# A change to a kernel

A Trainium2 kernel in Tile for eight cores. Each change is traced through the code before it is run; then its result is given, and at the end why.

## The inputs

From the reference program:

~~~python
D_MODEL = 1024
BATCH = 1
SEQ = 512
DEPTH = 1
D_RNN = D_MODEL
RNN_BLOCKS = 8
RNN_BLOCK_W = D_RNN // RNN_BLOCKS
CONV_RNN = 4
RG_LRU_C = 8.0
DIFF_HEADS = 4
DIFF_HEAD_DIM = 64
DIFF_QK = DIFF_HEADS * 2 * DIFF_HEAD_DIM
DIFF_WIDTH = DIFF_HEADS * 2 * DIFF_HEAD_DIM
FOX_HEADS = 8
FOX_HEAD_DIM = 64
FOX_WIDTH = FOX_HEADS * FOX_HEAD_DIM
N_BUCKETS = 32
MAX_EXACT = N_BUCKETS // 2
MAX_DISTANCE = 128
Q_BLOCK = 128
D_FF = ((8 * D_MODEL // 3 + 127) // 128) * 128
CONV_FFN = 3
N_BRANCH = 3
EPS = 1e-6
IN_WIDTHS = (D_RNN, D_RNN, DIFF_QK, DIFF_QK, DIFF_WIDTH, FOX_WIDTH, FOX_WIDTH, FOX_WIDTH, FOX_HEADS, N_BRANCH * D_MODEL)
N_IN = int(sum(IN_WIDTHS))
IN_SPLITS = tuple(int(v) for v in np.cumsum(IN_WIDTHS)[:-1])
kernel_name = "hybrid_rglru_diffattn_fox_gated_trunk"
~~~

The reference program's inputs, by name, type and shape, before any split over the cores:

~~~text
x: bfloat16 [1, 512, 1024]
norm1_g: bfloat16 [1, 1024]
w_in: bfloat16 [1, 1024, 8200]
rnn_conv_w: bfloat16 [1, 4, 1024]
rnn_conv_b: bfloat16 [1, 1024]
rg_w_r: bfloat16 [1, 8, 128, 128]
rg_b_r: bfloat16 [1, 1024]
rg_w_i: bfloat16 [1, 8, 128, 128]
rg_b_i: bfloat16 [1, 1024]
rg_a: bfloat16 [1, 1024]
diff_lq1: bfloat16 [1, 64]
diff_lk1: bfloat16 [1, 64]
diff_lq2: bfloat16 [1, 64]
diff_lk2: bfloat16 [1, 64]
diff_subln_g: bfloat16 [1, 128]
rel_bias: bfloat16 [32, 4]
fox_b_f: bfloat16 [1, 8]
gate_b: bfloat16 [1, 3, 1024]
w_br_rnn: bfloat16 [1, 1024, 1024]
w_br_diff: bfloat16 [1, 512, 1024]
w_br_fox: bfloat16 [1, 512, 1024]
w_out: bfloat16 [1, 1024, 1024]
norm2_g: bfloat16 [1, 1024]
ffn_up: bfloat16 [1, 1024, 5632]
ffn_conv_w: bfloat16 [1, 3, 5632]
ffn_conv_b: bfloat16 [1, 5632]
ffn_down: bfloat16 [1, 2816, 1024]
final_g: bfloat16 [1024]
~~~

## The kernel

This version passes the check below. Parts that the changes do not touch are left out, as marked.

~~~python
import math
import numpy as np
import ml_dtypes
import concourse.bass as bass
import concourse.tile as tile
from concourse import mybir
BF = mybir.dt.bfloat16
F32 = mybir.dt.float32
HF = mybir.dt.float16
A = mybir.AluOpType
AF = mybir.ActivationFunctionType
AX = mybir.AxisListType
C8 = ("core_a", "core_b", "hbm")
NEG = -1.0e30
def input_shard_spec():
    return {
        "rnn_conv_w": (None, None, C8),
        "rnn_conv_b": (None, C8),
        "rg_w_r": (None, C8, None, None),
        "rg_b_r": (None, C8),
        "rg_w_i": (None, C8, None, None),
        "rg_b_i": (None, C8),
# ... lines 23 to 34 left out
def _bucket(n):
    if n < 16:
        return n
    v = 16 + int(np.float32(np.log(np.float32(n) / np.float32(16.0))) / np.float32(math.log(8.0)) * np.float32(16.0))
    return min(v, 31)
def _consts():
    i = np.arange(128)
    ident = (i[:, None] == i[None, :]).astype(np.float32)
# ... lines 43 to 54 left out
def kernel(tc, ins, outs):
# ... lines 56 to 61 left out
    u_d = nc.dram_tensor("u_scratch", [1, 768], BF)
    NH = 2
    W = 512 // NH
    TH = 4 // NH
    LAM0 = 0.8 - 0.6 * math.exp(0.0)
    ROWS = [(0, 128), (128, 128), (256, 96)]
    with tc.sbuf_pool(name="const", bufs=1) as cp, tc.sbuf_pool(name="wts", bufs=1) as wp, \
# ... lines 69 to 71 left out
        x_t = [ap_.tile([128, 1024], BF, name=f"x_t{t}", tag=f"row{t}") for t in range(4)]
        xs = ins["x"][0].rearrange("(t p) c -> p t c", p=128)
        cpk = cp.tile([128, 4, 128], BF, name="cpk")
# ... lines 75 to 77 left out
        g1row = cp.tile([8, 128], BF, name="g1row")
        nc.gpsimd.dma_start(out=g1row[:], in_=ins["norm1_g"][0].rearrange("(a b) -> a b", b=128))
        relc = cp.tile([33, 1], BF, name="relc")
        nc.vector.memset(relc[32:33, :], NEG)
        nc.scalar.dma_start(out=relc[0:32, :], in_=ins["rel_bias"])
        oh_sb = cp.tile([33, 768], BF, name="oh_sb")
        nc.scalar.dma_start(out=oh_sb[:], in_=oh_d[:, :])
        NP = 14
        prow = cp.tile([NP, 128], BF, name="prow")
# ... lines 87 to 96 left out
        BUFS = {"mm": 2, "s": 2, "t": 2, "o": 2}
        def psum(tag, shape=(128, 512), dt=F32):
            return pp.tile(list(shape), dt, name=tag, tag=tag, bufs=BUFS[tag])
        def mm_ps(shape=(128, 512)):
            return psum("mm", shape)
        yr_all = [rp.tile([128, 8, 256], HF, name=f"yr_all{c}") for c in range(2)]
        yd_all = [rp.tile([128, 8, 128], HF, name=f"yd_all{c}") for c in range(2)]
        yf_all = [rp.tile([64, 8, 256], HF, name=f"yf_all{c}") for c in range(2)]
        m_all = [rp.tile([128, 8, W], BF, name=f"m_all{c}") for c in range(NH)]
        x1_all = [rp.tile([128, 8, W], BF, name=f"x1_all{c}") for c in range(NH)]
        ss_all = [rp.tile([128, 8, TH], F32, name=f"ss_all{c}") for c in range(NH)]
        h_all = [[rp.tile([128, 8, W], BF, name=f"h_all{c}_{j}") for j in range(3)] for c in range(NH)]
        x2_all = [rp.tile([128, 8, TH * 130], BF, name=f"x2_all{c}") for c in range(NH)]
        shared = [*yr_all, *yd_all, *yf_all, *m_all, *x1_all, *ss_all, *[t for l in h_all for t in l], *x2_all]
        with tc.collective(replica_groups=[list(range(8))], shared_outs=[t[:] for t in shared], sems=NH * 10) as cc:
            sem_i = [0]
            def ag(dst, src, pat="R p f -> S p R f"):
                k = sem_i[0]
                sem_i[0] += 1
                inc = cc.remote_dma_broadcast_einops(dst, src, remote_sem=cc.sems[k], repeat=pat)
                cc.wait_inc(cc.sems[k], inc, acquire=[dst])
            ident, anti, maskn, tri = (cpk[:, i, :] for i in range(4))
            w_in = ins["w_in"][0]
            def wslice(dst, src, off, n):
                nc.sync.dma_start(out=dst, in_=src[:, bass.ds(off, n)].rearrange("(k p) c -> p k c", p=128))
            def wtile(name, n=128, tag=None):
                return wp.tile([128, 8, n], BF, name=name, tag=tag or name)
            ident16 = cp.tile([128, 128], HF, name="ident16")
            onesb = cp.tile([128, 128], BF, name="onesb")
            nc.vector.memset(onesb[:], 1.0)
            wz = ap_.tile([128, 512], BF, name="wz", tag="kT")
            nc.vector.memset(wz[:], 0.0)
            mhalf = cp.tile([128, 8], F32, name="mhalf")
            nc.vector.memset(mhalf[:], -0.5)
            onesf = cp.tile([128, 128], F32, name="onesf")
            nc.vector.memset(onesf[:], 1.0)
            ccol = ap_.tile([128, 4, 128], HF, name="ccol")
            nc.vector.memset(ccol[:], 0.0)
            qz = [ap_.tile([128, 256], HF, name=f"qz{c}") for c in range(2)]
            for c in range(2):
                nc.vector.memset(qz[c][:], 0.0)
            xp = ap_.tile([128, 515], HF, name="xp")
            nc.vector.memset(xp[:, 0:3], 0.0)
            qaug = ap_.tile([128, 512], HF, name="qaug")
            kaug = ap_.tile([128, 512], HF, name="kaug")
            nc.vector.memset(qaug[:], 0.0)
            nc.vector.tensor_copy(ident16[:], ident)
            ident16 = ident16[:]
            for i in range(11):
                wps = psum("o", (128, 512))
                nc.tensor.matmul(wps[:], lhsT=onesb[:], rhs=wz[:], start=True, stop=True)
            u_sb = cp.tile([1, 768], BF, name="u_sb")
            ups_u = []
            for lo, n in ((0, 512), (512, 256)):
                ups_ = psum("o", (1, n))
                nc.tensor.matmul(ups_[:], lhsT=relc[:], rhs=oh_sb[:, lo:lo + n], start=True, stop=True)
                ups_u.append((lo, n, ups_))
            for lo, n, ups_ in ups_u:
                nc.scalar.activation(u_sb[:, lo:lo + n], ups_[:], AF.Copy)
            w_xr, w_v, w_dk, w_dq, w_fqk, w_gr = wtile("w_xr"), wtile("w_v", 193), wtile("w_dk"), wtile("w_dq"), wtile("w_fqk"), wtile("w_gr")
            w_g = wp.tile([128, 8, 3, 128], BF, name="w_g")
            wslice(w_xr[:], w_in, pid * 128, 128)
            wr = wp.tile([128, 2, 128], BF, name="wr")
            nc.sync.dma_start(out=wr[:, 0, :], in_=ins["rg_w_r"][0, 0])
            nc.sync.dma_start(out=wr[:, 1, :], in_=ins["rg_w_i"][0, 0])
            wslice(w_dk[:], w_in, (pid // 2) * 128 + 2560, 128)
            nc.sync.dma_start(out=u_d[:, :], in_=u_sb[:])
            wslice(w_dq[:], w_in, (pid // 2) * 128 + 2048, 128)
            wslice(w_v[:, :, 0:128], w_in, (pid // 2) * 128 + 3072, 128)
            hank = cp.tile([128, 512], BF, name="hank")
# ... lines 167 to 170 left out
            bf_c = cp.tile([128, 1], BF, name="bf_c")
# ... lines 172 to 175 left out
            fprow = cp.tile([4, 2, 352], BF, name="fprow")
            nc.sync.dma_start(out=fprow[0:3], in_=ins["ffn_conv_w"][0].rearrange("j (g c) -> j g c", g=2)[:, :, bass.ds(pid * 352, 352)])
            nc.sync.dma_start(out=fprow[3:4], in_=ins["ffn_conv_b"].rearrange("j (g c) -> j g c", g=2)[:, :, bass.ds(pid * 352, 352)])
            for b in range(3):
                wslice(w_g[:, :, b, :], w_in, pid * 128 + (5128 + 1024 * b), 128)
            gps = psum("t", (128, 8), BF)
            nc.tensor.transpose(gps[:], g1row[:], ident[0:8, 0:8])
            g1 = cp.tile([128, 8], F32, name="g1")
            nc.vector.tensor_copy(g1[:], gps[:])
            ss = ap_.tile([128, 4], F32, name="ss")
            rstd = ap_.tile([128, 4], F32, name="rstd")
            diag = ap_.tile([128, 4, 128], HF, name="diag")
            hT = ap_.tile([128, 8, 512], HF, name="hT")
            for t in range(4):
                junk = ap_.tile([128, 1024], BF, name="junk", tag="av" if t % 2 == 0 else "a2")
                if t % 2 == 0:
                    nc.scalar.activation(junk[:], x_t[t][:], AF.Square, scale=1.0 / 32, accum_out=ss[:, t:t + 1])
                else:
                    nc.vector.scalar_tensor_tensor(junk[:], x_t[t][:], 1.0 / 1024, x_t[t][:], A.mult, A.mult, accum_out=ss[:, t:t + 1])
                    h2 = slice(t - 1, t + 1)
                    nc.vector.tensor_scalar(ss[:, h2], ss[:, h2], 1e-6, None, A.add)
                    nc.gpsimd.tensor_tensor(rstd[:, h2], ss[:, h2], mhalf[:, 0:2], A.pow)
            for t in range(4):
                nc.vector.tensor_scalar(diag[:, t, :], ident, rstd[:, t:t + 1], None, A.mult)
            for hh_ in range(2):
                for kp, tag in enumerate(("mm", "s", "mm", "s")):
                    ps = psum(tag, (128, 2, 256))
                    for k2 in range(2):
                        kd = kp * 2 + k2
                        for t2 in range(2):
                            t = 2 * hh_ + t2
                            nc.tensor.matmul(ps[:, k2, t2 * 128:(t2 + 1) * 128], lhsT=x_t[t][:, kd * 128:(kd + 1) * 128], rhs=diag[:, t, :], start=True, stop=True)
                    for k2 in range(2):
                        kd = kp * 2 + k2
# ... lines 210 to 214 left out
            lqk = cp.tile([128, 4, 64], BF, name="lqk")
            for i, n in enumerate(("diff_lq1", "diff_lk1", "diff_lq2", "diff_lk2")):
                nc.gpsimd.dma_start(out=lqk[:, i, :], in_=ins[n].to_broadcast([128, 64]))
            nc.gpsimd.memset(qaug[64:65, :], -1.0)
            nc.gpsimd.memset(qaug[96:97, :], -1.0)
            trif = cp.tile([128, 128], F32, name="trif")
            nc.gpsimd.tensor_copy(trif[:], tri)
            ups = [ap_.tile([128, 2, 514], HF, name=f"up{j}") for j in range(3)]
            for u in ups:
                nc.gpsimd.memset(u[:, :, 0:2], 0.0)
            hhz = [ap_.tile([128, W], BF, name=f"hhz{c}") for c in range(NH)]
            for c in range(NH):
                nc.gpsimd.memset(hhz[c][:], 0.0)
            def proj(w, ps, ks=range(8), rhs=None):
                for kd in ks:
                    nc.tensor.matmul(ps, lhsT=w[:, kd, :], rhs=(hT[:, kd, :] if rhs is None else rhs(kd)), start=(kd == 0), stop=(kd == 7))
            pps = psum("t", (128, NP), BF)
            nc.tensor.transpose(pps[:], prow[:], ident[0:NP, 0:NP])
            pc = cp.tile([128, NP], F32, name="pc")
            nc.vector.tensor_copy(pc[:], pps[:])
            cw, cb, g2c, fgc = pc[:, 1:5], pc[:, 5:6], pc[:, 12:13], pc[:, 13:14]
            pch = cp.tile([128, 5], F32, name="pch")
            lnh = cp.tile([128, 1], F32, name="lnh")
            nc.gpsimd.memset(lnh[:], math.log(0.5))
            cdiag = cp.tile([128, 4, 128], HF, name="cdiag")
# ... lines 240 to 242 left out
            sgl = cp.tile([128, 1], F32, name="sgl")
            nc.vector.tensor_scalar(sgl[:], pc[:, 11:12], 1.0 - LAM0, None, A.mult)
            def ls_a(e, zz):
                nc.vector.scalar_tensor_tensor(e, zz, -1.0, zz, A.mult, A.min)
                nc.scalar.activation(e, e, AF.Exp)
            def ls_b(e):
                nc.scalar.activation(e, e, AF.Ln, bias=1.0)
            def ls_c(dst, e, zz):
                nc.vector.scalar_tensor_tensor(dst, zz, 0.0, e, A.min, A.subtract)
            lsa = cp.tile([128, 1], F32, name="lsa")
            lse1 = cp.tile([128, 1], F32, name="lse1")
# ... lines 254 to 256 left out
            sp4 = cp.tile([128, 2], F32, name="sp4")
# ... lines 258 to 262 left out
            kT = ap_.tile([128, 512], HF, name="kT", tag="kT")
# ... lines 264 to 269 left out
            xcb = ap_.tile([128, 512], HF, name="xcb")
# ... lines 271 to 278 left out
            for i in range(2):
                ps = mm_ps()
                nc.tensor.matmul(ps[:], lhsT=wr[:, i, :], rhs=xcb[:], start=True, stop=True)
                tt = ap_.tile([128, 512], F32, name=f"tgate{i}", tag=f"tgate{i}")
                nc.scalar.activation(tt[:], ps[:], AF.Tanh, scale=0.5, bias=pch[:, i:i + 1])
                tri_t.append(tt)
            tr, ti = tri_t
            av = ap_.tile([128, 512], F32, name="av", tag="av")
            a2 = ap_.tile([128, 512], F32, name="a2", tag="a2")
            def unit_s(L, score):
                s = psum("s", (128, L))
                score(s)
                nm = tp.tile([128, 1], F32, name="nm", bufs=4)
                nc.vector.tensor_reduce(nm[:], s[:], AX.X, A.max, negate=True)
                p = tp.tile([128, 512], HF, name="p", bufs=4)
                l = tp.tile([128, 1], F32, name="l", bufs=4)
                nc.scalar.activation(p[:, 0:L], s[:], AF.Exp, bias=nm[:], accum_out=l[:])
                return p, l
            def unit_r(u):
                rl = tp.tile([128, 1], F32, name="rl", bufs=4)
                nc.vector.reciprocal(rl[:], u[1][:])
                return u[0], rl
            def unit_t(L, p, rhs, dt, act):
# ... lines 302 to 307 left out
                pt = tp.tile([128, 512], HF, name="pt", bufs=3)
# ... lines 309 to 313 left out
            vv = ap_.tile([128, 4, 192], HF, name="vv")
            z = ap_.tile([128, 4], F32, name="z")
            def vproj(t):
                ps = mm_ps((128, 193))
                for kd in range(8):
                    nc.tensor.matmul(ps[:], lhsT=hT[:, kd, t * 128:(t + 1) * 128], rhs=w_v[:, kd, :], start=(kd == 0), stop=(kd == 7))
                nc.vector.tensor_copy(vv[:, t, :], ps[:, 0:192])
                nc.vector.tensor_scalar(z[:, t:t + 1], ps[:, 192:193], bf_c[:, 0:1], None, A.add)
            def d_s(a, c):
                L = 256 if a == 0 else 512
                off = 256 if a == 0 else 0
                def score(s):
                    nc.tensor.matmul(s[:], lhsT=qz[c][:, a * 128:(a + 1) * 128], rhs=kT[:, 0:L], start=True, stop=False)
                    nc.tensor.matmul(s[:], lhsT=anti, rhs=hank[:, off:off + L], start=False, stop=True)
                return unit_s(L, score)
            def d_t(a, u):
                return unit_t(256 if a == 0 else 512, u[0], ident16, HF, False)
            def pv(o, pt, vcols, nb, swap=False):
                for b in range(nb):
                    x_, y_ = pt[:, b * 128:(b + 1) * 128], vv[:, b, vcols]
                    nc.tensor.matmul(o, lhsT=y_ if swap else x_, rhs=x_ if swap else y_, start=(b == 0), stop=(b == nb - 1))
            yd = [ap_.tile([128, 128], HF, name=f"yd{c}") for c in range(2)]
            def d_pv1(a, u, pt):
                o = psum("o", (128, 128))
                pv(o[:], pt, slice(0, 128), 2 + 2 * a)
                rc = tp.tile([128, 1], F32, name="rc")
                nc.vector.tensor_tensor(rc[:], u[1][:], lam[:], A.mult)
                o1 = tp.tile([128, 128], F32, name="o1")
                nc.vector.tensor_scalar(o1[:], o[:], rc[:], None, A.mult)
                return o1
            def d_pv0(a, u, pt, o1):
                o = psum("o", (128, 128))
                pv(o[:], pt, slice(0, 128), 2 + 2 * a)
                od = tp.tile([128, 128], F32, name="od")
                nc.vector.scalar_tensor_tensor(od[:], o[:], u[1][:], o1[:], A.mult, A.subtract)
                return od
            def d_sq(od):
                sso = tp.tile([128, 1], F32, name="sso")
                oj = tp.tile([128, 128], F32, name="oj")
                nc.scalar.activation(oj[:], od[:], AF.Square, scale=1.0 / math.sqrt(128.0), accum_out=sso[:])
                return sso
            def d_rs(sso):
                nc.vector.tensor_scalar(sso[:], sso[:], 1e-6, None, A.add)
                rso = tp.tile([128, 1], F32, name="rso")
                nc.gpsimd.tensor_tensor(rso[:], sso[:], mhalf[:, 0:1], A.pow)
                return rso
            def d_on(od, rso):
                on = tp.tile([128, 128], HF, name="on")
                nc.vector.tensor_scalar(on[:], od[:], rso[:], None, A.mult)
                return on
            def d_out(a, on):
                tps = psum("t", (128, 128), HF)
                nc.tensor.transpose(tps[:], on[:], ident16)
                nc.vector.tensor_scalar(yd[a][:], tps[:], sgl[:], None, A.mult)
                ag(yd_all[a][:], yd[a][:])
            yf = [ap_.tile([64, 256], HF, name=f"yf{c}") for c in range(2)]
            def f_s(i):
                L = 128 * (i + 1)
                def score(s):
                    nc.tensor.matmul(s[:], lhsT=qaug[:, i * 128:(i + 1) * 128], rhs=kaug[:, 0:L], start=True, stop=False)
                    nc.tensor.matmul(s[:, L - 128:L], lhsT=ident, rhs=maskn, start=False, stop=True)
                return unit_s(L, score)
            def f_r(u):
                p, rl = unit_r(u)
                dg = tp.tile([128, 128], HF, name="dgf", bufs=2)
                nc.vector.tensor_scalar(dg[:], ident, rl[:], None, A.mult)
                return p, dg
            def f_t(i, u):
                return unit_t(128 * (i + 1), u[0], u[1][:], F32, True)
            def f_pv(i, pt):
                o = psum("o", (64, 128))
                pv(o[:], pt, slice(128, 192), i + 1, swap=True)
                nc.vector.tensor_copy(yf[i // 2][:, (i % 2) * 128:(i % 2 + 1) * 128], o[:])
                if i % 2 == 1:
                    ag(yf_all[i // 2][:], yf[i // 2][:])
            tg = [ap_.tile([128, 512], HF, name=f"tg{b}") for b in range(3)]
            def gate(b, c):
                cs = slice(c * W, (c + 1) * W)
                ps = mm_ps((128, W))
                proj(w_g[:, :, b, :], ps[:], rhs=lambda kd: hT[:, kd, cs])
                nc.scalar.activation(tg[b][:, cs], ps[:], AF.Tanh, scale=0.5, bias=pch[:, 2 + b:3 + b])
            hr = ap_.tile([128, 512], F32, name="hr")
            gx = ap_.tile([128, 512], F32, name="gx", tag="tgate0")
            gs = ap_.tile([128, 512], F32, name="gs", tag="tgate1")
            def rnn_proj(c):
                cs = slice(c * W, (c + 1) * W)
                ps = mm_ps((128, W))
                proj(w_gr, ps[:], rhs=lambda kd: hT[:, kd, cs])
                nc.scalar.activation(gx[:, cs], ps[:], AF.Copy)
                nc.scalar.activation(gs[:, cs], gx[:, cs], AF.Square, scale=math.sqrt(0.044715))
            def rnn_g1(c):
                cs = slice(c * W, (c + 1) * W)
                nc.vector.scalar_tensor_tensor(gs[:, cs], gs[:, cs], 1.0, gx[:, cs], A.add, A.mult)
            def rnn_tanh(c):
                cs = slice(c * W, (c + 1) * W)
                nc.scalar.activation(gs[:, cs], gs[:, cs], AF.Tanh, scale=math.sqrt(2.0 / math.pi))
            def rnn_scan(c):
                cs = slice(c * W, (c + 1) * W)
                nc.vector.tensor_tensor_scan(hr[:, cs], av[:, cs], ix[:, cs], 0.0 if c == 0 else hr[:, c * W - 1:c * W], A.mult, A.add)
            def rnn_out(c):
                cs = slice(c * W, (c + 1) * W)
                nc.vector.scalar_tensor_tensor(gs[:, cs], gs[:, cs], 1.0, gx[:, cs], A.add, A.mult)
                yr = ap_.tile([128, W], HF, name=f"yr{c}")
                nc.vector.scalar_tensor_tensor(yr[:], gs[:, cs], 0.5, hr[:, cs], A.mult, A.mult)
                ag(yr_all[c][:], yr[:])
            w_brd = wp.tile([128, 4, 128], BF, name="w_brd")
# ... lines 420 to 422 left out
            w_brf = wp.tile([64, 8, 128], BF, name="w_brf")
# ... lines 424 to 426 left out
            xo_sb = ap_.tile([128, 4, 128], BF, name="xo_sb")
            nc.sync.dma_start(out=xo_sb[:], in_=ins["x"][0][:, bass.ds(pid * 128, 128)].rearrange("(t p) c -> p t c", p=128))
            w_up = wp.tile([128, 8, 2, 352], BF, name="w_up")
            for g in range(2):
                wslice(w_up[:, :, g, :], ins["ffn_up"][0], pid * 352 + 2816 * g, 352)
            w_dn = wp.tile([128, 8, 3, 128], BF, name="w_dn")
# ... lines 433 to 435 left out
            xoT = ap_.tile([128, 512], BF, name="xoT")
            fpc = cp.tile([128, 6, 4], F32, name="fpc")
            fdiag = ap_.tile([128, 3, 3, 128], HF, name="fdiag")
            fgb = cp.tile([128, 128], F32, name="fgb")
            gd = cp.tile([128, 128], BF, name="gd")
            def prep_xo():
                tps = psum("t", (128, 512), BF)
                for t in range(4):
                    nc.tensor.transpose(tps[:, t * 128:(t + 1) * 128], xo_sb[:, t, :], ident)
                nc.vector.tensor_copy(xoT[:], tps[:])
            def prep_ffn():
                fps = psum("t", (128, 6, 4), BF)
                for g in range(2):
                    for j, (o_, n) in enumerate(ROWS):
                        nc.tensor.transpose(fps[0:n, g * 3 + j, :], fprow[:, g, o_:o_ + n], ident[0:4, 0:4])
                nc.gpsimd.memset(fpc[:], 0.0)
                for g in range(2):
                    nc.vector.tensor_copy(fpc[:, 3 * g:3 * g + 2, :], fps[:, 3 * g:3 * g + 2, :])
                    nc.vector.tensor_copy(fpc[0:96, 3 * g + 2, :], fps[0:96, 3 * g + 2, :])
                for j in range(3):
                    for i in range(3):
                        nc.gpsimd.tensor_scalar(fdiag[:, j, i, :], ident, fpc[:, j, i:i + 1], None, A.mult)
            def prep_fg():
                nc.gpsimd.tensor_scalar(gd[:], ident, fgc, None, A.mult)
            def prep_fgb():
                gps = psum("s", (128, 128))
                nc.tensor.matmul(gps[:], lhsT=onesb[:], rhs=gd[:], start=True, stop=True)
                nc.vector.tensor_copy(fgb[:], gps[:])
            ydv = [y[:].rearrange("p (h b) i -> p h b i", b=2) for y in yd_all]
            bm = {}
            def branches_a(c):
                cs = slice(c * W, (c + 1) * W)
                ps0 = mm_ps((128, W))
                for h in range(4):
                    nc.tensor.matmul(ps0[:], lhsT=w_brd[:, h, :], rhs=ydv[c][:, h], start=(h == 0), stop=(h == 3))
                m0 = ap_.tile([128, W], F32, name=f"m0_{c}", tag=f"mw0_{c}")
                nc.vector.scalar_tensor_tensor(m0[:], tg[1][:, cs], 1.0, ps0[:], A.add, A.mult)
                ps1 = mm_ps((128, W))
                for r in range(8):
                    nc.tensor.matmul(ps1[:], lhsT=w_brr[:, r, :], rhs=yr_all[c][:, r, :], start=(r == 0), stop=(r == 7))
                m1 = ap_.tile([128, W], F32, name=f"m1_{c}", tag=f"mw1_{c}")
                nc.vector.scalar_tensor_tensor(m1[:], tg[0][:, cs], 1.0, ps1[:], A.add, A.mult)
                nc.vector.tensor_tensor(m0[:], m0[:], m1[:], A.add)
                bm[c] = (m0, m1)
            def branches_b(c):
                cs = slice(c * W, (c + 1) * W)
                m0, m1 = bm[c]
                ps2 = mm_ps((128, W))
                for r in range(8):
                    nc.tensor.matmul(ps2[:], lhsT=w_brf[:, r, :], rhs=yf_all[c][:, r, :], start=(r == 0), stop=(r == 7))
                nc.vector.scalar_tensor_tensor(m1[:], tg[2][:, cs], 1.0, ps2[:], A.add, A.mult)
                mb = ap_.tile([128, W], BF, name=f"mb{c}")
                nc.vector.tensor_tensor(mb[:], m0[:], m1[:], A.add)
                ag(m_all[c][:], mb[:])
            x1n = ap_.tile([128, 4, 128], F32, name="x1n", tag="tgate0")
            x1_ = [None] * NH
            def x1_send(c):
                cs = slice(c * W, (c + 1) * W)
                ps = mm_ps((128, W))
                for r in range(8):
                    nc.tensor.matmul(ps[:], lhsT=w_o[:, r, :], rhs=m_all[c][:, r, :], start=(r == 0), stop=(r == 7))
                x1 = ap_.tile([128, W], F32, name=f"x1_{c}", tag=f"mw0_{c}")
                nc.vector.scalar_tensor_tensor(x1[:], ps[:], 0.5, xoT[:, cs], A.mult, A.add)
                x1b = ap_.tile([128, W], BF, name=f"x1b{c}")
                nc.vector.tensor_scalar(x1b[:], x1[:], g2c, None, A.mult)
                ag(x1_all[c][:], x1b[:])
                x1s = ap_.tile([128, W], HF, name=f"x1s{c}")
                nc.scalar.activation(x1s[:], x1[:], AF.Square)
                x1_[c] = x1
                return x1s
            def ss_send(c, x1s):
                sps = psum("o", (128, TH))
                for t in range(TH):
                    nc.tensor.matmul(sps[:, t:t + 1], lhsT=x1s[:, t * 128:(t + 1) * 128], rhs=onesb[:, 0:1], start=True, stop=True)
                ssp = ap_.tile([128, TH], F32, name=f"ssp{c}")
                nc.vector.tensor_copy(ssp[:], sps[:])
                ag(ss_all[c][:], ssp[:])
            x1h_ = [None] * NH
            def x1_half(c):
                x1h_[c] = ap_.tile([128, W], HF, name=f"x1h{c}")
                nc.gpsimd.tensor_copy(x1h_[c][:], x1_[c][:])
            def x1_nat(c):
                x1h = x1h_[c]
                tps = psum("t", (128, W), HF)
                for t in range(TH):
                    nc.tensor.transpose(tps[:, t * 128:(t + 1) * 128], x1h[:, t * 128:(t + 1) * 128], ident16)
                nc.scalar.activation(x1n[:, c * TH:(c + 1) * TH, :].rearrange("p t c -> p (t c)"), tps[:], AF.Copy)
            rsb = [None] * NH
            dgs = [None] * NH
            def rstd2_a(c):
                ss2 = ap_.tile([128, TH], F32, name=f"ss2_{c}")
                nc.vector.tensor_reduce(ss2[:], ss_all[c][:].rearrange("p r t -> p t r"), AX.X, A.add)
                nc.vector.tensor_scalar(ss2[:], ss2[:], 1.0 / 1024, 1e-6, A.mult, A.add)
                rs2 = ap_.tile([128, TH], F32, name=f"rs2_{c}")
                nc.gpsimd.tensor_tensor(rs2[:], ss2[:], mhalf[:, 0:TH], A.pow)
                dgs[c] = []
                for t in range(TH):
                    dg = tp.tile([128, 128], HF, name="dg", bufs=4)
                    nc.vector.tensor_scalar(dg[:], ident, rs2[:, t:t + 1], None, A.mult)
                    dgs[c].append(dg)
            def rstd2_b(c):
                rps = psum("o", (128, W))
                for t in range(TH):
                    nc.tensor.matmul(rps[:, t * 128:(t + 1) * 128], lhsT=onesb[:], rhs=dgs[c][t][:], start=True, stop=True)
                r_ = ap_.tile([128, W], F32, name=f"rsb{c}", tag=f"mw1_{c}")
                nc.scalar.activation(r_[:], rps[:], AF.Copy)
                rsb[c] = r_
            def up_mm(c, j, gs_=(0, 1), ps=None):
                o_, n = ROWS[j]
                ps = ps if ps is not None else mm_ps((128, 2, W))
                for g in gs_:
                    for kd in range(8):
                        nc.tensor.matmul(ps[0:n, g, :], lhsT=w_up[:, kd, g, o_:o_ + n], rhs=x1_all[c][:, kd, :], start=(kd == 0), stop=(kd == 7))
                return ps
            def up_evac(c, j, ps):
                n, b = ROWS[j][1], c * W
                nc.vector.tensor_tensor(ups[j][0:n, :, 2 + b:2 + b + W], ps[0:n], rsb[c][0:n, :].unsqueeze(1).to_broadcast([n, 2, W]), A.mult)
            def taps(c, j):
                n, b = ROWS[j][1], c * W
                u, k = ups[j], 3 + j
                uv = tp.tile([128, W], HF, name="uv", bufs=3)
                nc.scalar.activation(uv[0:n, :], u[0:n, 1, 2 + b:2 + b + W], AF.Identity, scale=fpc[0:n, k, 2:3], bias=fpc[0:n, k, 3:4])
                nc.vector.scalar_tensor_tensor(uv[0:n, :], u[0:n, 1, 1 + b:1 + b + W], fpc[0:n, k, 1:2], uv[0:n, :], A.mult, A.add)
                nc.vector.scalar_tensor_tensor(uv[0:n, :], u[0:n, 1, b:b + W], fpc[0:n, k, 0:1], uv[0:n, :], A.mult, A.add)
                return uv
            def conv(c, j):
                n, b = ROWS[j][1], c * W
                u = ups[j]
                cps_ = psum("s", (128, W))
                for i in range(3):
                    nc.tensor.matmul(cps_[0:n, :], lhsT=fdiag[0:n, j, i, 0:n], rhs=u[0:n, 0, b + i:b + i + W], start=(i == 0), stop=(i == 2))
                ug = tp.tile([128, W], HF, name="ug", bufs=3)
                nc.scalar.activation(ug[0:n, :], cps_[0:n, :], AF.Gelu_apprx_tanh, bias=fpc[0:n, j, 3:4])
                return ug
            def hsend(c, j, ug, uv):
                n = ROWS[j][1]
                hh = hhz[c] if n < 128 else ap_.tile([128, W], BF, name=f"hh{c}{j}")
                nc.vector.tensor_tensor(hh[0:n, :], ug[0:n, :], uv[0:n, :], A.mult)
                ag(h_all[c][j][:], hh[:])
            dps = [None] * NH
            def down(c, j):
                n = ROWS[j][1]
                if j == 0:
                    dps[c] = psum("t", (128, W))
                for t in range(TH):
                    for r in range(8):
                        nc.tensor.matmul(dps[c][:, t * 128:(t + 1) * 128], lhsT=h_all[c][j][0:n, r, t * 128:(t + 1) * 128], rhs=w_dn[0:n, r, j, :],
                                         start=(j == 0 and t == 0 and r == 0), stop=(j == 2 and r == 7), skip_group_check=True)
            def x2_send(c):
                x2 = ap_.tile([128, TH, 128], F32, name=f"x2_{c}", tag=f"mw0_{c}")
                nc.vector.tensor_tensor(x2[:].rearrange("p t c -> p (t c)"), dps[c][:], x1n[:, c * TH:(c + 1) * TH, :].rearrange("p t c -> p (t c)"), A.add)
                x2b = ap_.tile([128, TH * 130], BF, name=f"x2b{c}")
                nc.vector.tensor_tensor(x2b[:, 0:W].rearrange("p (t c) -> p t c", t=TH), x2[:], fgb[:].unsqueeze(1).to_broadcast([128, TH, 128]), A.mult)
                ss3 = ap_.tile([128, TH], F32, name=f"ss3_{c}")
                for t in range(TH):
                    j2 = tp.tile([128, 128], F32, name="j2", tag="oj")
                    nc.scalar.activation(j2[:], x2[:, t, :], AF.Square, scale=1.0 / 32, accum_out=ss3[:, t:t + 1])
                nc.vector.tensor_copy(x2b[:, W:W + TH], ss3[:])
                nc.vector.tensor_tensor(x2b[:, W + TH:W + 2 * TH], ss3[:], x2b[:, W:W + TH], A.subtract)
                ag(x2_all[c][:], x2b[:])
            def final(c):
                ss4 = ap_.tile([128, TH], F32, name=f"ss4_{c}")
                nc.vector.tensor_reduce(ss4[:], x2_all[c][:, :, W:W + 2 * TH].rearrange("p r (l t) -> p t r l", t=TH), AX.XY, A.add)
                nc.vector.tensor_scalar(ss4[:], ss4[:], 1e-6, None, A.add)
                rs4 = ap_.tile([128, TH], F32, name=f"rs4_{c}")
                nc.gpsimd.tensor_tensor(rs4[:], ss4[:], mhalf[:, 0:TH], A.pow)
                for t in range(TH):
                    of_ = ap_.tile([128, 8, 128], BF, name=f"of{c}{t}", tag=f"row{c * TH + t}")
                    src = x2_all[c][:, :, t * 128:(t + 1) * 128]
                    nc.vector.tensor_scalar(of_[:], src, rs4[:, t:t + 1], None, A.mult)
                    row = (c * TH + t) * 128
                    nc.sync.dma_start(out=out[0, row:row + 128, :], in_=of_[:].rearrange("p r c -> p (r c)"))
            lprod = cp.tile([128, 2, 64], F32, name="lprod")
            nc.vector.tensor_tensor(lprod[:], lqk[:, 0:4:2, :], lqk[:, 1:4:2, :], A.mult)
            lsum = cp.tile([128, 2], F32, name="lsum")
            nc.vector.tensor_reduce(lsum[:], lprod[:], AX.X, A.add)
            uA1 = d_s(0, 1)
            uA0 = d_s(0, 0)
            nc.scalar.activation(a2[:], tr[:], AF.Exp, scale=sp4[:, 1:2], bias=sp4[:, 1:2])
            nc.scalar.activation(av[:], tr[:], AF.Exp, scale=sp4[:, 0:1], bias=sp4[:, 0:1])
            lexp = cp.tile([128, 2], F32, name="lexp")
            nc.scalar.activation(lexp[:], lsum[:], AF.Exp)
            ix = ap_.tile([128, 512], F32, name="ix")
# ... lines 619 to 629 left out
            lsg = ap_.tile([128, 4], F32, name="lsg")
            lse4 = ap_.tile([128, 4], F32, name="lse4")
# ... lines 632 to 634 left out
            lam = cp.tile([128, 1], F32, name="lam")
# ... lines 636 to 640 left out
            ssA = d_sq(odA)
            nc.scalar.activation(a2[:], a2[:], AF.Exp, scale=0.5, bias=lnh[:])
            ps = mm_ps()
            proj(w_fqk, ps[:])
            nc.vector.tensor_scalar(qaug[0:64, :], ps[0:64, :], 0.125, None, A.mult)
            cps = psum("o", (128, 4))
            nc.tensor.matmul(cps[:], lhsT=trif[:], rhs=lsg[:], start=True, stop=False)
            for t in range(3):
                nc.tensor.matmul(cps[:, t + 1:4], lhsT=onesf[:], rhs=lsg[:, t:t + 1].to_broadcast([128, 3 - t]), start=False, stop=(t == 2))
            nc.vector.tensor_copy(ccol[:, :, 64:65], cps[:].unsqueeze(2))
            nc.vector.tensor_tensor(ccol[:, :, 96:97], cps[:].unsqueeze(2), ccol[:, :, 64:65], A.subtract)
            nc.vector.tensor_copy(kaug[0:64, :], ps[64:128, :])
            rnn_proj(0)
            gate(1, 0)
            cck = mm_ps()
            for t in range(4):
                nc.tensor.matmul(cck[:, t * 128:(t + 1) * 128], lhsT=ccol[:, t, :], rhs=ident16, start=True, stop=True)
            nc.scalar.activation(kaug[64:128, :], cck[64:128, :], AF.Copy)
            rsA = d_rs(ssA)
            nc.vector.tensor_tensor(ix[:], a2[:], ix[:], A.mult)
# ... lines 661 to 686 left out
            prep_xo()
            gate(1, 1)
# ... lines 689 to 692 left out
            rnn_out(1)
# ... lines 694 to 696 left out
            uF2 = f_r(uF2)
            uF3 = f_r(uF3)
            rsB = d_rs(ssB)
            branches_a(0)
# ... lines 701 to 703 left out
            branches_b(0)
# ... lines 705 to 707 left out
            gate(0, 1)
            gate(2, 1)
            prep_fgb()
            gdum = cp.tile([128, 1], F32, name="gdum")
            nc.scalar.activation(gdum[:], mhalf[:, 0:1], AF.Gelu_apprx_tanh)
            s0 = x1_send(0)
            ss_send(0, s0)
            x1_half(0)
            branches_a(1)
            branches_b(1)
            rstd2_a(0)
            x1_nat(0)
            u00 = up_mm(0, 0)
            rstd2_b(0)
            up_evac(0, 0, u00)
            v00 = taps(0, 0)
            s1 = x1_send(1)
            u01 = up_mm(0, 1, (0,))
            ss_send(1, s1)
            x1_half(1)
            up_mm(0, 1, (1,), u01)
            up_evac(0, 1, u01)
            g00 = conv(0, 0)
            v01 = taps(0, 1)
            hsend(0, 0, g00, v00)
            x1_nat(1)
            u02 = up_mm(0, 2)
            up_evac(0, 2, u02)
            g01 = conv(0, 1)
            rstd2_a(1)
            v02 = taps(0, 2)
            hsend(0, 1, g01, v01)
            u10 = up_mm(1, 0)
            rstd2_b(1)
            up_evac(1, 0, u10)
            g02 = conv(0, 2)
            v10 = taps(1, 0)
            hsend(0, 2, g02, v02)
            u11 = up_mm(1, 1)
            up_evac(1, 1, u11)
            g10 = conv(1, 0)
            v11 = taps(1, 1)
            hsend(1, 0, g10, v10)
            u12 = up_mm(1, 2)
            up_evac(1, 2, u12)
            g11 = conv(1, 1)
            v12 = taps(1, 2)
            hsend(1, 1, g11, v11)
            down(0, 0)
            g12 = conv(1, 2)
            hsend(1, 2, g12, v12)
            down(0, 1)
            down(0, 2)
            x2_send(0)
            down(1, 0)
            down(1, 1)
            down(1, 2)
            x2_send(1)
            final(0)
            final(1)
~~~

## The check

Each version is built for the chip and then run in the instruction-level simulator with its race detector on. The run must end, and the outputs must be finite and agree with the reference within bounds. A version can fail by a data race, a semaphore race, a deadlock, NaN or inf, wrong values, a read of memory that it has not written, or a refusal by the build. The simulator fills memory that was never written with NaN and refuses most reads of bytes that still belong to an earlier tile. Tile gives a tile its slot at its first write; tiles of one tag take their slots in the order in which the code first writes them, while other ready work may be reordered; a deadlock over slots is found when the kernel is built.

## Change 1, to the kernel above

~~~diff
--- before.py
+++ after.py
@@ -105,10 +105,10 @@
         m_all = [rp.tile([128, 8, W], BF, name=f"m_all{c}") for c in range(NH)]
         x1_all = [rp.tile([128, 8, W], BF, name=f"x1_all{c}") for c in range(NH)]
         ss_all = [rp.tile([128, 8, TH], F32, name=f"ss_all{c}") for c in range(NH)]
-        h_all = [[rp.tile([128, 8, W], BF, name=f"h_all{c}_{j}") for j in range(3)] for c in range(NH)]
-        x2_all = [rp.tile([128, 8, TH * 130], BF, name=f"x2_all{c}") for c in range(NH)]
+        h_all = [[rp.tile([ROWS[j][1], 8, W], BF, name=f"h_all{c}_{j}") for j in range(3)] for c in range(NH)]
+        x2_all = [rp.tile([128, 8, 130], BF, name=f"x2_all{t}") for t in range(4)]
         shared = [*yr_all, *yd_all, *yf_all, *m_all, *x1_all, *ss_all, *[t for l in h_all for t in l], *x2_all]
-        with tc.collective(replica_groups=[list(range(8))], shared_outs=[t[:] for t in shared], sems=NH * 10) as cc:
+        with tc.collective(replica_groups=[list(range(8))], shared_outs=[t[:] for t in shared], sems=NH * 9 + 4) as cc:
             sem_i = [0]
             def ag(dst, src, pat="R p f -> S p R f"):
                 k = sem_i[0]
@@ -142,7 +142,7 @@
             nc.vector.memset(qaug[:], 0.0)
             nc.vector.tensor_copy(ident16[:], ident)
             ident16 = ident16[:]
-            for i in range(11):
+            for i in range(5):
                 wps = psum("o", (128, 512))
                 nc.tensor.matmul(wps[:], lhsT=onesb[:], rhs=wz[:], start=True, stop=True)
             u_sb = cp.tile([1, 768], BF, name="u_sb")
@@ -151,6 +151,29 @@
                 ups_ = psum("o", (1, n))
                 nc.tensor.matmul(ups_[:], lhsT=relc[:], rhs=oh_sb[:, lo:lo + n], start=True, stop=True)
                 ups_u.append((lo, n, ups_))
+            gps = psum("t", (128, 8), BF)
+            nc.tensor.transpose(gps[:], g1row[:], ident[0:8, 0:8])
+            for i in range(6):
+                wps = psum("o", (128, 512))
+                nc.tensor.matmul(wps[:], lhsT=onesb[:], rhs=wz[:], start=True, stop=True)
+            ss = ap_.tile([128, 4], F32, name="ss")
+            rstd = ap_.tile([128, 4], F32, name="rstd")
+            diag = ap_.tile([128, 4, 128], HF, name="diag")
+            hT = ap_.tile([128, 8, 512], HF, name="hT")
+            ssb = ap_.tile([128, 4], F32, name="ssb")
+            junk = [ap_.tile([128, 1024], BF, name="junk", tag=f"a{k}") for k in ("v", "2")]
+            for t in range(4):
+                nc.scalar.activation(junk[0][:, 0:512], x_t[t][:, 0:512], AF.Square, scale=1.0 / 32, accum_out=ss[:, t:t + 1])
+                nc.vector.scalar_tensor_tensor(junk[1][:, 0:512], x_t[t][:, 512:1024], 1.0 / 1024, x_t[t][:, 512:1024], A.mult, A.mult, accum_out=ssb[:, t:t + 1])
+                if t % 2 == 1:
+                    h2 = slice(t - 1, t + 1)
+                    nc.vector.scalar_tensor_tensor(ss[:, h2], ss[:, h2], 1e-6, ssb[:, h2], A.add, A.add)
+                    nc.gpsimd.tensor_tensor(rstd[:, h2], ss[:, h2], mhalf[:, 0:2], A.pow)
+                if t == 1:
+                    g1 = cp.tile([128, 8], F32, name="g1")
+                    nc.vector.tensor_copy(g1[:], gps[:])
+            for t in range(4):
+                nc.vector.tensor_scalar(diag[:, t, :], ident, rstd[:, t:t + 1], None, A.mult)
             for lo, n, ups_ in ups_u:
                 nc.scalar.activation(u_sb[:, lo:lo + n], ups_[:], AF.Copy)
             w_xr, w_v, w_dk, w_dq, w_fqk, w_gr = wtile("w_xr"), wtile("w_v", 193), wtile("w_dk"), wtile("w_dq"), wtile("w_fqk"), wtile("w_gr")
@@ -178,25 +201,6 @@
             nc.sync.dma_start(out=fprow[3:4], in_=ins["ffn_conv_b"].rearrange("j (g c) -> j g c", g=2)[:, :, bass.ds(pid * 352, 352)])
             for b in range(3):
                 wslice(w_g[:, :, b, :], w_in, pid * 128 + (5128 + 1024 * b), 128)
-            gps = psum("t", (128, 8), BF)
-            nc.tensor.transpose(gps[:], g1row[:], ident[0:8, 0:8])
-            g1 = cp.tile([128, 8], F32, name="g1")
-            nc.vector.tensor_copy(g1[:], gps[:])
-            ss = ap_.tile([128, 4], F32, name="ss")
-            rstd = ap_.tile([128, 4], F32, name="rstd")
-            diag = ap_.tile([128, 4, 128], HF, name="diag")
-            hT = ap_.tile([128, 8, 512], HF, name="hT")
-            for t in range(4):
-                junk = ap_.tile([128, 1024], BF, name="junk", tag="av" if t % 2 == 0 else "a2")
-                if t % 2 == 0:
-                    nc.scalar.activation(junk[:], x_t[t][:], AF.Square, scale=1.0 / 32, accum_out=ss[:, t:t + 1])
-                else:
-                    nc.vector.scalar_tensor_tensor(junk[:], x_t[t][:], 1.0 / 1024, x_t[t][:], A.mult, A.mult, accum_out=ss[:, t:t + 1])
-                    h2 = slice(t - 1, t + 1)
-                    nc.vector.tensor_scalar(ss[:, h2], ss[:, h2], 1e-6, None, A.add)
-                    nc.gpsimd.tensor_tensor(rstd[:, h2], ss[:, h2], mhalf[:, 0:2], A.pow)
-            for t in range(4):
-                nc.vector.tensor_scalar(diag[:, t, :], ident, rstd[:, t:t + 1], None, A.mult)
             for hh_ in range(2):
                 for kp, tag in enumerate(("mm", "s", "mm", "s")):
                     ps = psum(tag, (128, 2, 256))
@@ -222,9 +226,6 @@
             ups = [ap_.tile([128, 2, 514], HF, name=f"up{j}") for j in range(3)]
             for u in ups:
                 nc.gpsimd.memset(u[:, :, 0:2], 0.0)
-            hhz = [ap_.tile([128, W], BF, name=f"hhz{c}") for c in range(NH)]
-            for c in range(NH):
-                nc.gpsimd.memset(hhz[c][:], 0.0)
             def proj(w, ps, ks=range(8), rhs=None):
                 for kd in ks:
                     nc.tensor.matmul(ps, lhsT=w[:, kd, :], rhs=(hT[:, kd, :] if rhs is None else rhs(kd)), start=(kd == 0), stop=(kd == 7))
@@ -277,7 +278,7 @@
             nc.vector.tensor_scalar(qz[1][64:128, :], ps[64:128, :], 0.125, None, A.mult)
             tri_t = []
             for i in range(2):
-                ps = mm_ps()
+                ps = psum("o")
                 nc.tensor.matmul(ps[:], lhsT=wr[:, i, :], rhs=xcb[:], start=True, stop=True)
                 tt = ap_.tile([128, 512], F32, name=f"tgate{i}", tag=f"tgate{i}")
                 nc.scalar.activation(tt[:], ps[:], AF.Tanh, scale=0.5, bias=pch[:, i:i + 1])
@@ -569,42 +570,39 @@
                 return ug
             def hsend(c, j, ug, uv):
                 n = ROWS[j][1]
-                hh = hhz[c] if n < 128 else ap_.tile([128, W], BF, name=f"hh{c}{j}")
-                nc.vector.tensor_tensor(hh[0:n, :], ug[0:n, :], uv[0:n, :], A.mult)
+                hh = ap_.tile([n, W], BF, name=f"hh{c}{j}")
+                nc.vector.tensor_tensor(hh[:], ug[0:n, :], uv[0:n, :], A.mult)
                 ag(h_all[c][j][:], hh[:])
             dps = [None] * NH
-            def down(c, j):
+            def down(c, j, ts=None):
                 n = ROWS[j][1]
                 if j == 0:
                     dps[c] = psum("t", (128, W))
-                for t in range(TH):
+                for t in (range(TH) if ts is None else ts):
                     for r in range(8):
-                        nc.tensor.matmul(dps[c][:, t * 128:(t + 1) * 128], lhsT=h_all[c][j][0:n, r, t * 128:(t + 1) * 128], rhs=w_dn[0:n, r, j, :],
+                        nc.tensor.matmul(dps[c][:, t * 128:(t + 1) * 128], lhsT=h_all[c][j][:, r, t * 128:(t + 1) * 128], rhs=w_dn[0:n, r, j, :],
                                          start=(j == 0 and t == 0 and r == 0), stop=(j == 2 and r == 7), skip_group_check=True)
-            def x2_send(c):
-                x2 = ap_.tile([128, TH, 128], F32, name=f"x2_{c}", tag=f"mw0_{c}")
-                nc.vector.tensor_tensor(x2[:].rearrange("p t c -> p (t c)"), dps[c][:], x1n[:, c * TH:(c + 1) * TH, :].rearrange("p t c -> p (t c)"), A.add)
-                x2b = ap_.tile([128, TH * 130], BF, name=f"x2b{c}")
-                nc.vector.tensor_tensor(x2b[:, 0:W].rearrange("p (t c) -> p t c", t=TH), x2[:], fgb[:].unsqueeze(1).to_broadcast([128, TH, 128]), A.mult)
-                ss3 = ap_.tile([128, TH], F32, name=f"ss3_{c}")
-                for t in range(TH):
-                    j2 = tp.tile([128, 128], F32, name="j2", tag="oj")
-                    nc.scalar.activation(j2[:], x2[:, t, :], AF.Square, scale=1.0 / 32, accum_out=ss3[:, t:t + 1])
-                nc.vector.tensor_copy(x2b[:, W:W + TH], ss3[:])
-                nc.vector.tensor_tensor(x2b[:, W + TH:W + 2 * TH], ss3[:], x2b[:, W:W + TH], A.subtract)
-                ag(x2_all[c][:], x2b[:])
-            def final(c):
-                ss4 = ap_.tile([128, TH], F32, name=f"ss4_{c}")
-                nc.vector.tensor_reduce(ss4[:], x2_all[c][:, :, W:W + 2 * TH].rearrange("p r (l t) -> p t r l", t=TH), AX.XY, A.add)
+            def x2_send(c, t):
+                g = c * TH + t
+                x2 = ap_.tile([128, 128], F32, name=f"x2_{g}", tag=f"x2_{g}")
+                nc.vector.tensor_tensor(x2[:], dps[c][:, t * 128:(t + 1) * 128], x1n[:, g, :], A.add)
+                x2b = ap_.tile([128, 130], BF, name=f"x2b{g}")
+                ss3 = ap_.tile([128, 1], F32, name=f"ss3_{g}")
+                j2 = tp.tile([128, 128], F32, name="j2", tag="oj")
+                nc.scalar.activation(j2[:], x2[:], AF.Square, scale=1.0 / 32, accum_out=ss3[:])
+                nc.vector.tensor_tensor(x2b[:, 0:128], x2[:], fgb[:], A.mult)
+                nc.vector.tensor_copy(x2b[:, 128:129], ss3[:])
+                nc.vector.tensor_tensor(x2b[:, 129:130], ss3[:], x2b[:, 128:129], A.subtract)
+                ag(x2_all[g][:], x2b[:])
+            def final(g):
+                ss4 = ap_.tile([128, 1], F32, name=f"ss4_{g}")
+                nc.vector.tensor_reduce(ss4[:], x2_all[g][:, :, 128:130], AX.XY, A.add)
                 nc.vector.tensor_scalar(ss4[:], ss4[:], 1e-6, None, A.add)
-                rs4 = ap_.tile([128, TH], F32, name=f"rs4_{c}")
-                nc.gpsimd.tensor_tensor(rs4[:], ss4[:], mhalf[:, 0:TH], A.pow)
-                for t in range(TH):
-                    of_ = ap_.tile([128, 8, 128], BF, name=f"of{c}{t}", tag=f"row{c * TH + t}")
-                    src = x2_all[c][:, :, t * 128:(t + 1) * 128]
-                    nc.vector.tensor_scalar(of_[:], src, rs4[:, t:t + 1], None, A.mult)
-                    row = (c * TH + t) * 128
-                    nc.sync.dma_start(out=out[0, row:row + 128, :], in_=of_[:].rearrange("p r c -> p (r c)"))
+                rs4 = ap_.tile([128, 1], F32, name=f"rs4_{g}")
+                nc.gpsimd.tensor_tensor(rs4[:], ss4[:], mhalf[:, 0:1], A.pow)
+                of_ = ap_.tile([128, 8, 128], BF, name=f"of{g}", tag=f"row{g}")
+                nc.vector.tensor_scalar(of_[:], x2_all[g][:, :, 0:128], rs4[:], None, A.mult)
+                nc.sync.dma_start(out=out[0, g * 128:(g + 1) * 128, :], in_=of_[:].rearrange("p r c -> p (r c)"))
             lprod = cp.tile([128, 2, 64], F32, name="lprod")
             nc.vector.tensor_tensor(lprod[:], lqk[:, 0:4:2, :], lqk[:, 1:4:2, :], A.mult)
             lsum = cp.tile([128, 2], F32, name="lsum")
@@ -643,6 +641,7 @@
             ps = mm_ps()
             proj(w_fqk, ps[:])
             nc.vector.tensor_scalar(qaug[0:64, :], ps[0:64, :], 0.125, None, A.mult)
+            rnn_proj(0)
             cps = psum("o", (128, 4))
             nc.tensor.matmul(cps[:], lhsT=trif[:], rhs=lsg[:], start=True, stop=False)
             for t in range(3):
@@ -650,7 +649,6 @@
             nc.vector.tensor_copy(ccol[:, :, 64:65], cps[:].unsqueeze(2))
             nc.vector.tensor_tensor(ccol[:, :, 96:97], cps[:].unsqueeze(2), ccol[:, :, 64:65], A.subtract)
             nc.vector.tensor_copy(kaug[0:64, :], ps[64:128, :])
-            rnn_proj(0)
             gate(1, 0)
             cck = mm_ps()
             for t in range(4):
@@ -684,36 +682,36 @@
             rnn_tanh(1)
             uB1 = unit_r(uB1)
             uB0 = unit_r(uB0)
-            prep_xo()
-            gate(1, 1)
+            gate(0, 1)
             ptB1 = d_t(1, uB1)
             ptB0 = d_t(1, uB0)
             uF2 = f_s(2)
             uF3 = f_s(3)
-            rnn_out(1)
             o1B = d_pv1(1, uB1, ptB1)
             odB = d_pv0(1, uB0, ptB0, o1B)
             ssB = d_sq(odB)
+            branches_a(0)
             uF2 = f_r(uF2)
             uF3 = f_r(uF3)
             rsB = d_rs(ssB)
-            branches_a(0)
+            branches_b(0)
+            rnn_out(1)
             ptF2 = f_t(2, uF2)
             ptF3 = f_t(3, uF3)
             onB = d_on(odB, rsB)
-            branches_b(0)
+            gate(1, 1)
             f_pv(2, ptF2)
             f_pv(3, ptF3)
             d_out(1, onB)
-            gate(0, 1)
+            prep_xo()
             gate(2, 1)
             prep_fgb()
             gdum = cp.tile([128, 1], F32, name="gdum")
             nc.scalar.activation(gdum[:], mhalf[:, 0:1], AF.Gelu_apprx_tanh)
             s0 = x1_send(0)
-            ss_send(0, s0)
             x1_half(0)
             branches_a(1)
+            ss_send(0, s0)
             branches_b(1)
             rstd2_a(0)
             x1_nat(0)
@@ -722,46 +720,50 @@
             up_evac(0, 0, u00)
             v00 = taps(0, 0)
             s1 = x1_send(1)
-            u01 = up_mm(0, 1, (0,))
+            u01 = up_mm(0, 1)
             ss_send(1, s1)
             x1_half(1)
-            up_mm(0, 1, (1,), u01)
             up_evac(0, 1, u01)
             g00 = conv(0, 0)
+            hsend(0, 0, g00, v00)
             v01 = taps(0, 1)
-            hsend(0, 0, g00, v00)
             x1_nat(1)
             u02 = up_mm(0, 2)
             up_evac(0, 2, u02)
             g01 = conv(0, 1)
+            hsend(0, 1, g01, v01)
             rstd2_a(1)
             v02 = taps(0, 2)
-            hsend(0, 1, g01, v01)
             u10 = up_mm(1, 0)
             rstd2_b(1)
+            g02 = conv(0, 2)
             up_evac(1, 0, u10)
-            g02 = conv(0, 2)
+            hsend(0, 2, g02, v02)
             v10 = taps(1, 0)
-            hsend(0, 2, g02, v02)
             u11 = up_mm(1, 1)
             up_evac(1, 1, u11)
             g10 = conv(1, 0)
+            hsend(1, 0, g10, v10)
             v11 = taps(1, 1)
-            hsend(1, 0, g10, v10)
             u12 = up_mm(1, 2)
             up_evac(1, 2, u12)
             g11 = conv(1, 1)
+            hsend(1, 1, g11, v11)
             v12 = taps(1, 2)
-            hsend(1, 1, g11, v11)
             down(0, 0)
             g12 = conv(1, 2)
             hsend(1, 2, g12, v12)
             down(0, 1)
             down(0, 2)
-            x2_send(0)
+            x2_send(0, 0)
+            x2_send(0, 1)
             down(1, 0)
             down(1, 1)
-            down(1, 2)
-            x2_send(1)
             final(0)
+            down(1, 2, (0,))
+            x2_send(1, 0)
+            down(1, 2, (1,))
             final(1)
+            x2_send(1, 1)
+            final(2)
+            final(3)
~~~

### Trace

1. The diff, in order.
 - `h_all` becomes `[ROWS[j][1], 8, W]`, so 96 partitions for j=2. `x2_all` becomes four `[128, 8, 130]` tiles, and `sems=NH * 9 + 4`.
 - The warm-up loop is split 5 + 6 (PSUM tag "o"). `gps` (tag "t"), `ss`, `rstd`, `diag`, `hT` and the norm loop move up; `ssb` and a two-element `junk` list (tags "av", "a2") are new.
 - `hhz` is removed.
 - The gate matmuls for `tri_t` go from tag "mm" to "o".
 - `hsend` takes a fresh `[n, W]` tile. `down` gains `ts`. `x2_send` and `final` work per 128-row tile, with new tags `x2_{g}` and `row{g}`.
 - `rnn_proj(0)`, `prep_xo`, the gates, `branches_*`, `rnn_out(1)`, `ss_send(0, s0)`, the `hsend` calls and the tail are reordered.

2. Semaphores: does 22 match the number of `ag` calls? yd 2, yf 2, yr 2, m 2, x1 2, ss 2, h 6, x2 4 gives 22, with k running 0..21. `NH * 9 + 4` is 22. Each k is used once, so no wait can be met by another transfer's increment. Trace order is the same on every core, so sender and receiver name the same semaphore.

3. Remote shapes. `hh` is `[96, W]` and `h_all[c][2]` is `[96, 8, 256]`: p=96, R=8, f=256. `yf` already goes over 64 partitions by the same call. The consumers read `h_all[c][j][:, r, ...]`, 96 rows, against `w_dn[0:n, r, j, :]`, 96 rows. The zero padding of `hhz` is no longer read: the old matmul also took only `0:n`. `nc.vector.tensor_tensor(hh[:], ...)` writes every byte that is sent.

4. Warm-up and slots of "o" (bufs 2). Five `wps`, then two `ups_`, then six more `wps`. The sixth `wps` needs the slot of `ups_u[0]`, whose reader `nc.scalar.activation(u_sb[:, lo:lo + n], ups_[:], AF.Copy)` stands later in the code. Can that lock? The ScalarE work ahead of that copy is four `AF.Square` on `x_t`, writing `junk[0]` and `ss`; none needs a TensorE result. The copies need only `ups_`, written before the blocked `wps`. Even with each engine in strict program order, ScalarE reaches the copies, the slots open and TensorE continues. VectorE's `g1` copy needs `gps`, transposed before the six `wps`. No cycle.

5. Norm arithmetic. ScalarE sums (x/32)^2 over columns 0:512 into `ss[:, t]`; VectorE sums x*x/1024 over 512:1024 into `ssb[:, t]`. At t=1, `h2` is 0:2 and at t=3 it is 2:4; `ss + 1e-6 + ssb` is the mean square plus eps. Both columns of each pair are written before use. `junk[0]` is rewritten four times by one engine, `junk[1]` likewise, and neither is read. Each takes 2048 bytes, the same as `av` and `a2`. `mhalf`, `ident` and `g1row` are written above the new position. `g1` is bound at t=1, before the `hT` loop, whose scaling lines are left out.

6. `tri_t` in tag "o": two one-bank tiles, each read by its own Tanh. Their predecessors in the printed lines are the warm-up tiles, done long before. Later users of "o" need only those Tanh reads. The output is still fp32 and one 2 KiB bank.

7. `rnn_proj(0)` moved ahead of `cps`. It writes `gx` and `gs` in tags tgate0 and tgate1. The statements it now precedes are the `cps` matmuls, two `ccol` writes and the `kaug` copy; none reads the tgate tiles, so their last readers remain earlier in the code. In "mm" (bufs 2) the fqk `ps` keeps one slot and `rnn_proj` takes the other. `gate(1, 0)` takes whichever "mm" slot comes free first; even if it had to wait for the `kaug` copy, that copy depends on neither this gate nor an "mm" tile after it. This closes.

8. Middle reorder. `branches_a(0)` needs yd, yr, `tg[1]` and `tg[0]` for c=0. Its old place was after these same hidden lines, and the visible lines it passes (`f_r`, `d_rs`, `prep_xo`, `gate(1, 1)`, `rnn_out(1)`) produce none of them. `branches_b(0)` passes only `f_t`, `d_on` and `rnn_out(1)`; yf half 0 is sent in the left-out block above. For c=1, `gate(0,1)`, `gate(1,1)`, `gate(2,1)`, `rnn_out(1)`, `f_pv(3)` and `d_out(1)` all come before `branches_a(1)`. `prep_xo` comes before `x1_send(0)`, the first reader of `xoT`. `ss_send(0, s0)` follows `branches_a(1)` but precedes `rstd2_a(0)`. Across cores, each send precedes in program order any wait that depends on it.

9. FFN order. `hsend(0,0)` now precedes `taps(0,1)`; it needs only `g00` and `v00`. "uv" and "ug" have 3 buffers: the fourth, `v10`, needs `hsend(0,0)`, well ahead. `conv(0,2)` before `up_evac(1,0)`: the first reads `ups[2]` columns 0..257, the second writes `ups[0]`. `up_mm(0,1)` with both g in one call opens group g=1 only after g=0 is complete, so clearing the bank's bits loses no partial sum.

10. `down(1, 2, (0,))`, then `x2_send(1, 0)`, then `down(1, 2, (1,))`. Does VectorE read columns 0:128 of `dps[1]` while TensorE writes 128:256 of that bank? The Trainium skill's PSUM page makes disjoint columns of one bank and quadrant a collision still. Both are accesses of one tile, and Tile orders any same-bank pair from two engines within a tensor, so the second matmuls wait for the read. Values: `start` is true only at j=0, t=0, r=0. The t=1 columns then overwrite at j=0, r=0 and accumulate for j=1,2, with no later clear. The PSUM page also allows a synchronised read in mid-accumulation. Columns 0:128 have had all 24 matmuls by then.

11. `x2_send(c, t)`: g runs 0,1,2,3. Column 128 holds bf16 of `ss3`, column 129 the remainder. `final(g)` reduces `[128, 8, 2]` over XY to `[128, 1]`, the sum over ranks of both parts; then eps, pow, and the scale by `rs4`. All 130 columns are written before the send. The `x1n[:, g, :]` index agrees with `c * TH + t`. `of_` takes `row{g}`, released after the last reads of `x_t[g]` in the hT matmuls. `final(0)` waits on g=0 sends, which every core issues beforehand.

12. Space. `x2_all` is 8320 bytes before and after. Four `x2` add 2048, the two new j=2 `hh` tiles replace `hhz` at equal cost, and small tiles add about 300 with padding. Growth is about 2.3 KiB per partition. Summing printed tiles: rp 69.9 KB, weights 40.5 KB, `ap_` about 70 KB, tp about 14 to 15 KB, const about 12 KB. That is around 202 to 203 KiB against roughly 208. The default `bufs` of tp and several tiles are in left-out lines, so the total cannot be formed exactly. It remains an open risk rather than a finding.

13. Weighing. No race, cycle, unwritten read or wrong value follows from the printed lines. The riskiest new access is the `dps[1]` read between the two `down(1, 2, ...)` calls; same-tile bank ordering and `start=(j == 0 and t == 0 and r == 0)` close it. Tight SBUF is the remaining doubt. The forecast is a pass.

Verdict before the run: it passes the check (chance of passing: 77 in 100).

### Result

The version passed the check.

## Why change 1 passed

A near version read memory that it had not written, or went out of bounds:

~~~text
concourse.bass_interp.WorkerFailure: Worker process crashed during simulation: 1 (exit code 1), 2 (exit code 1), 3 (exit code 1), 4 (exit code 1), 5 (exit code 1), 6 (exit code 1), 7 (exit code 1), 8 (exit code 1)
Worker 1 raised RuntimeError: Attempt to read data for sbuf tensor u_sb_204 (id: 48) accessed memory that's uninitialized
(The other workers' errors are in this exception's `raised`, and on stderr.)
~~~

From that version to this one:

~~~diff
--- before.py
+++ after.py
@@ -152,4 +152,29 @@
                 nc.tensor.matmul(ups_[:], lhsT=relc[:], rhs=oh_sb[:, lo:lo + n], start=True, stop=True)
                 ups_u.append((lo, n, ups_))
+            gps = psum("t", (128, 8), BF)
+            nc.tensor.transpose(gps[:], g1row[:], ident[0:8, 0:8])
+            for i in range(6):
+                wps = psum("o", (128, 512))
+                nc.tensor.matmul(wps[:], lhsT=onesb[:], rhs=wz[:], start=True, stop=True)
+            ss = ap_.tile([128, 4], F32, name="ss")
+            rstd = ap_.tile([128, 4], F32, name="rstd")
+            diag = ap_.tile([128, 4, 128], HF, name="diag")
+            hT = ap_.tile([128, 8, 512], HF, name="hT")
+            ssb = ap_.tile([128, 4], F32, name="ssb")
+            junk = [ap_.tile([128, 1024], BF, name="junk", tag=f"a{k}") for k in ("v", "2")]
+            for t in range(4):
+                nc.scalar.activation(junk[0][:, 0:512], x_t[t][:, 0:512], AF.Square, scale=1.0 / 32, accum_out=ss[:, t:t + 1])
+                nc.vector.scalar_tensor_tensor(junk[1][:, 0:512], x_t[t][:, 512:1024], 1.0 / 1024, x_t[t][:, 512:1024], A.mult, A.mult, accum_out=ssb[:, t:t + 1])
+                if t % 2 == 1:
+                    h2 = slice(t - 1, t + 1)
+                    nc.vector.scalar_tensor_tensor(ss[:, h2], ss[:, h2], 1e-6, ssb[:, h2], A.add, A.add)
+                    nc.gpsimd.tensor_tensor(rstd[:, h2], ss[:, h2], mhalf[:, 0:2], A.pow)
+                if t == 1:
+                    g1 = cp.tile([128, 8], F32, name="g1")
+                    nc.vector.tensor_copy(g1[:], gps[:])
+            for t in range(4):
+                nc.vector.tensor_scalar(diag[:, t, :], ident, rstd[:, t:t + 1], None, A.mult)
+            for lo, n, ups_ in ups_u:
+                nc.scalar.activation(u_sb[:, lo:lo + n], ups_[:], AF.Copy)
             w_xr, w_v, w_dk, w_dq, w_fqk, w_gr = wtile("w_xr"), wtile("w_v", 193), wtile("w_dk"), wtile("w_dq"), wtile("w_fqk"), wtile("w_gr")
             w_g = wp.tile([128, 8, 3, 128], BF, name="w_g")
@@ -177,29 +202,4 @@
             for b in range(3):
                 wslice(w_g[:, :, b, :], w_in, pid * 128 + (5128 + 1024 * b), 128)
-            gps = psum("t", (128, 8), BF)
-            nc.tensor.transpose(gps[:], g1row[:], ident[0:8, 0:8])
-            for i in range(6):
-                wps = psum("o", (128, 512))
-                nc.tensor.matmul(wps[:], lhsT=onesb[:], rhs=wz[:], start=True, stop=True)
-            ss = ap_.tile([128, 4], F32, name="ss")
-            rstd = ap_.tile([128, 4], F32, name="rstd")
-            diag = ap_.tile([128, 4, 128], HF, name="diag")
-            hT = ap_.tile([128, 8, 512], HF, name="hT")
-            ssb = ap_.tile([128, 4], F32, name="ssb")
-            junk = [ap_.tile([128, 1024], BF, name="junk", tag=f"a{k}") for k in ("v", "2")]
-            for t in range(4):
-                nc.scalar.activation(junk[0][:, 0:512], x_t[t][:, 0:512], AF.Square, scale=1.0 / 32, accum_out=ss[:, t:t + 1])
-                nc.vector.scalar_tensor_tensor(junk[1][:, 0:512], x_t[t][:, 512:1024], 1.0 / 1024, x_t[t][:, 512:1024], A.mult, A.mult, accum_out=ssb[:, t:t + 1])
-                if t % 2 == 1:
-                    h2 = slice(t - 1, t + 1)
-                    nc.vector.scalar_tensor_tensor(ss[:, h2], ss[:, h2], 1e-6, ssb[:, h2], A.add, A.add)
-                    nc.gpsimd.tensor_tensor(rstd[:, h2], ss[:, h2], mhalf[:, 0:2], A.pow)
-                if t == 1:
-                    g1 = cp.tile([128, 8], F32, name="g1")
-                    nc.vector.tensor_copy(g1[:], gps[:])
-            for t in range(4):
-                nc.vector.tensor_scalar(diag[:, t, :], ident, rstd[:, t:t + 1], None, A.mult)
-            for lo, n, ups_ in ups_u:
-                nc.scalar.activation(u_sb[:, lo:lo + n], ups_[:], AF.Copy)
             for hh_ in range(2):
                 for kp, tag in enumerate(("mm", "s", "mm", "s")):
~~~

The most breakable place is the moved block's new home relative to `u_sb`. The late copy `nc.scalar.activation(u_sb[:, lo:lo + n], ups_[:], AF.Copy)` is the only printed write of `u_sb`, and `nc.sync.dma_start(out=u_d[:, :], in_=u_sb[:])` reads it.

In the near version the whole block, these copies included, stood after the `w_g` loads, hence after that DMA. Tile derives dependencies from the order in which the code issues accesses, so the DMA had no earlier write to wait for and read unwritten bytes. The message names the tensor: "sbuf tensor u_sb_204 ... accessed memory that's uninitialized". Both lines that touch `u_sb` are printed, so the pair is firm.

In this version the block is placed before the `w_xr, w_v, ...` line, and its last loop writes columns 0:512 and 512:768, all 768, before the DMA is issued. The rule, write before read in code order, comes from the code's order and the check's unwritten-memory rule; the message confirms it.

The other risk, the partial `down(1, 2, (0,))`, is held by Tile's ordering of same-bank accesses within one tensor and by `start=(j == 0 and t == 0 and r == 0)`.

On a chip. No chip run of this version is shown, and a pass in the simulator leaves that open.

The trace in hindsight. The forecast was right. Step 4 traced the `u_sb` copies for slots of "o" only; the deciding order, copies before the `u_d` DMA, was never checked.

At least two statements are false, though neither touches the result. Step 1 calls `row{g}` a new tag, but the old `of_` already took `row{c * TH + t}`, the same four tags. Step 8 says that `branches_b(0)` "passes only `f_t`, `d_on` and `rnn_out(1)`", but `prep_xo()` and `gate(1, 1)` also stood before it and now follow it; neither writes what it reads.

Step 12's sums rest on left-out lines; the pass settles that the tiles fit. Steps 5 to 8 also rest partly on left-out lines.

To carry over. When a block that produces a tile is moved in a Tile kernel, check that its writes still stand in the code before every read, DMA reads to scratch DRAM included, since a read issued first has no write to wait for.
